# A change to a kernel

A Trainium2 kernel in raw Bass. Each change is traced through the code before it is run; then its result is given, and at the end why.

## The inputs

From the reference program:

~~~python
D_MODEL = 1024
BATCH = 1
SEQ = 256
DEPTH = 2
N_A_LAYERS = DEPTH // 2
N_B_LAYERS = DEPTH - N_A_LAYERS
QB = 128
DA_HEAD_DIM = 64
DA_HEADS = D_MODEL // (2 * DA_HEAD_DIM)
DA_QK = DA_HEADS * 2 * DA_HEAD_DIM
DA_V = DA_HEADS * 2 * DA_HEAD_DIM
DA_IN = 2 * DA_QK + DA_V + DA_V
LAMBDA_INIT = tuple(0.8 - 0.6 * math.exp(-0.3 * l) for l in range(N_A_LAYERS))
SB_HEAD_DIM = 64
SB_HEADS = D_MODEL // SB_HEAD_DIM
SB_W = SB_HEADS * SB_HEAD_DIM
SB_IN = SB_W + SB_W
ROPE_THETA = 500000.0
ROT_DIM = DA_HEAD_DIM // 4
RMS_EPS = 1e-6
N_AB_LAYERS = (DEPTH + 1) // 2
N_C_LAYERS = DEPTH // 2
M_HEADS = 4
M_QK_DIM = 64
M_V_DIM = 128
M_CHUNK = 64
GATE_SOFTCAP = 15.0
G_HEADS = 4
G_K_DIM = 128
G_V_DIM = 128
G_CHUNK = 64
SHORT_CONV = 4
C_HEADS = 8
C_K_DIM = D_MODEL // C_HEADS
C_V_DIM = D_MODEL // C_HEADS
C_CHUNK = 32
D_FF = 2816
FFN_CONV = 3
EPS = 1e-6
M_QK = M_HEADS * M_QK_DIM
M_V = M_HEADS * M_V_DIM
G_QK = G_HEADS * G_K_DIM
G_V = G_HEADS * G_V_DIM
def setup_inputs(seed=0):
    out = dict(first_inputs(seed))
    for name, value in second_inputs(seed + 1).items():
        if name != "x":
            out[name + "_2"] = value
    return out
def setup_inputs(seed=0):
    import zlib
    import numpy as np
    out = dict(_drawn_inputs(seed))
    spreads = {}
    factors = {'a_q_norm': 3.567,
     'a_k_norm': 3.083,
     'a_lk2': 8.0,
     'a_subln': 2.781,
     'kv_norm': 4.094,
     'b_norm': 3.904,
     'norm_gains_2': 3.275,
     'ab_m_norm_2': 8.0,
     'ab_g_a_log_2': 8.0,
     'ab_g_dt_bias_2': 3.098,
     'ab_g_norm_2': 8.0,
     'c_lb_logits_2': 8.0,
     'c_norm_2': 8.0,
     'ffn_conv_b_2': 8.0}
    for name, (base, spread) in spreads.items():
        noise = np.random.default_rng([zlib.crc32(name.encode()), seed]).standard_normal(out[name].shape)
        drawn = base * np.exp(spread * noise) if base else spread * noise
        out[name] = __import__('jax').numpy.asarray(drawn.astype(out[name].dtype))
    for name, factor in factors.items():
        out[name] = (out[name] * factor).astype(out[name].dtype)
    return out
~~~

## The kernel

This version passes the check below. Parts that the changes do not touch are left out, as marked.

~~~python
import math
import numpy as np
import concourse.bass as bass
from concourse import mybir
F32 = mybir.dt.float32
F32R = mybir.dt.float32r
I32 = mybir.dt.int32
ALU = mybir.AluOpType
ACT = mybir.ActivationFunctionType
AX = mybir.AxisListType
P = 128
D = 1024
S = 256
ST = S // P
KT = D // P
NC = 512
EPS = 1e-6
DA_HEADS, DA_DIM = 8, 64
SB_HEADS, SB_DIM = 16, 64
M_HEADS, G_HEADS, C_HEADS = 4, 4, 8
D_FF = 2816
FT = D_FF // P
LAMBDA_INIT = 0.8 - 0.6 * math.exp(-0.3 * 0)
ROPE_THETA, ROT = 500000.0, 16
LEVELS = [1, 2, 4, 8, 16, 32, 64]
NEG = -1.0e30
SCR = 13312
AB_MQK, AB_MV, AB_MO, AB_MG, AB_GQKV, AB_GG, AB_GAB = 0, 512, 1024, 1536, 1544, 3080, 3592
ROW = {}
def _rows():
    at = 0
    for name, n in [("a_norm", 8), ("kv_norm", 8), ("b_norm", 8), ("subln", 1), ("n00", 8), ("n02", 8),
                    ("n10", 8), ("n12", 8), ("m_norm", 4), ("g_norm", 4), ("c_norm", 8), ("lb", 16),
                    ("conv_m", 16)]:
        ROW[name] = at
        at += n
    assert at <= P
    ROW["conv_g"] = P
    for l in range(2):
        for i, name in enumerate(("tap0", "tap1", "tap2", "bias")):
            ROW[f"{name}_{l}"] = (2 + 2 * l + i // 2) * P + (i % 2) * 2 * FT
_rows()
ROW_COUNTS = [105, 48, 88, 88, 88, 88]
CONST = {}
def _const():
    at = 0
    for name, n in [("ident", P), ("upper", P), ("after", P), ("sb_neg", P), ("neg_ones", P), ("ones", P),
                    ("causal_neg", P), ("sb_mask", 3 * P), ("sb_bias", 3 * P), ("levels", P * len(LEVELS)),
                    ("cos", ST * ROT // 2), ("sin", ST * ROT // 2), ("select", 4 * P)]:
        CONST[name] = (at, n)
        at += n
    return at
N_CONST = _const()
# ... lines 54 to 56 left out
    def put(name, value):
        at, n = CONST[name]
        t[:, at:at + n] = value
# ... lines 60 to 72 left out
    half = ROT // 2
# ... lines 74 to 82 left out
class Count:
    def __init__(self, nc, name, all_counts):
        self.sem, self.name, self.a, self.b = nc.alloc_semaphore(name), name, 0, 0
        all_counts.append(self)
    def now(self):
        return (self, self.a, self.b)
def before(token):
    return (token[0], token[1] - token[2], token[2])
class Queue:
    def __init__(self, prog, eng, name):
        self.prog, self.eng, self.count, self.seen = prog, eng, Count(prog.nc, name, prog.counts), {}
    def wait(self, *tokens):
        for t in tokens:
            if t is None:
                continue
            if isinstance(t, list):
                self.wait(*t)
                continue
            c, a, b = t
            if b == 0 and a <= 0:
                continue
            if any(bb == b and aa >= a for aa, bb in self.seen.get(c, ())):
                continue
            self.seen.setdefault(c, []).append((a, b))
            if self.prog.dry:
                continue
            assert a >= 1, (c.name, a, b)
            self.eng.wait_ge(c.sem, a + self.prog.i * b if b else a)
    def __call__(self, make, *tokens, inc=None, by=1):
        self.wait(*tokens)
        c = inc or self.count
        if not self.prog.dry:
            make().then_inc(c.sem, by)
        c.a += by
        return c.now()
    def many(self, makes, *tokens, inc=None):
        self.wait(*tokens)
        c = inc or self.count
        if not self.prog.dry:
            for m in makes[:-1]:
                m()
            makes[-1]().then_inc(c.sem, 1)
        c.a += 1
        return c.now()
class Program:
    def __init__(self, nc):
        self.nc, self.counts, self.dry, self.i = nc, [], False, 0
        self.pe = Queue(self, nc.tensor, "pe_done")
        self.act = Queue(self, nc.scalar, "act_done")
        self.dve = Queue(self, nc.vector, "dve_done")
        self.pool = Queue(self, nc.gpsimd, "pool_done")
        self.sp = Queue(self, nc.sync, "sp_dma")
        self.queues = [self.pe, self.act, self.dve, self.pool, self.sp]
    def counter(self, name):
        return Count(self.nc, name, self.counts)
    def loop(self, n, body, state):
        start = [(c, c.a) for c in self.counts]
        seen = [{k: list(v) for k, v in q.seen.items()} for q in self.queues]
        self.dry = True
        end = body(0, state)
        self.dry = False
        step = {c: c.a - a for c, a in start}
        for c, a in start:
            c.a, c.b = a, step[c]
        for q, s in zip(self.queues, seen):
            q.seen = {k: list(v) for k, v in s.items()}
        state = {k: (t[0], t[1] - step[t[0]], step[t[0]]) for k, t in end.items()}
        with self.nc.Fori(0, n) as i:
            self.i = i
            body(i, state)
        self.i = 0
        for c, a in start:
            assert c.a == a + step[c]
            c.a, c.b = a + n * step[c], 0
        for q, s in zip(self.queues, seen):
            q.seen = s
        return {k: (t[0], t[0].a - (step[t[0]] - (t[1] - dict(start)[t[0]])), 0) for k, t in end.items()}
def build(nc, a, out, table):
    g = Program(nc)
    pe, act, dve, pool, sp = g.pe, g.act, g.dve, g.pool, g.sp
    def sb(name, *shape, dt=F32):
        return nc.alloc_sbuf_tensor(name, [P, *shape], dt)
    half = KT // 2
    piece = half * NC
    raw = [sb(f"raw{i}", piece) for i in range(2)]
    w_hi = [sb(f"w_hi{i}", piece, dt=F32R) for i in range(2)]
    w_lo = [sb(f"w_lo{i}", piece, dt=F32R) for i in range(2)]
    x_res = sb("x_res", ST, D)
    normed = sb("normed", ST, D)
    big = sb("big", 4 * ST * D)
    feat = sb("feat", 16, S)
    scr_at = nc.sbuf_base
    scr = sb("scr", SCR)
    def over_scr(name, at, *shape):
        return nc.alloc_sbuf_tensor_at(name, [P, *shape], F32R, offset=scr_at + 4 * at)
    u_t = (sb("u_hi", KT, S, dt=F32R), over_scr("u_lo", SCR - 2048, KT, S))
    u2_t = (sb("u2_hi", KT, S, dt=F32R), over_scr("u2_lo", SCR - 4096, KT, S))
    y_t = (u2_t[0], u_t[1])
    hid = [(over_scr(f"hid_hi{i}", 2048 + i * 2 * S, S), over_scr(f"hid_lo{i}", 2048 + (2 * i + 1) * S, S))
           for i in range(2)]
    const = sb("const", N_CONST)
    cols = sb("cols", 6 * P)
    post_gain = feat[:, 0:4, :].rearrange("p a b -> p (a b)")
    qk_gain = sb("qk_gain", 2, DA_DIM)
    lam_in = sb("lam_in", 4, DA_DIM)
    small = sb("small", 640)
    psum = nc.alloc_psum_tensor("psum", [P, 8, NC], F32)
    def c_(name, lo=0, hi=None):
        at, n = CONST[name]
        return const[:, at + lo:at + (n if hi is None else hi)]
    def col(name, j=0, tile=None):
        k = ROW[name]
        return cols[:, bass.ds(k + j, 1)] if not isinstance(j, int) else cols[:, k + j:k + j + 1]
    def view(buf, at, *dims):
        n = 1
        for d in dims:
            n *= d
        v = buf[:, at:at + n]
        if len(dims) == 1:
            return v
        names = "abcd"[:len(dims)]
        return v.rearrange(f"p ({' '.join(names)}) -> p {' '.join(names)}",
                           **{m: d for m, d in zip(names[1:], dims[1:])})
    small_at = [0]
    def tiny(*dims):
        n = int(np.prod(dims))
        v = view(small, small_at[0], *dims)
        small_at[0] += n
        assert small_at[0] <= 640
        return v
    ident = c_("ident")
    def mm(o, lhs, rhs, start=True, stop=True, loose=False):
        kw = {"skip_group_check": True} if loose else {}
        return lambda: nc.tensor.matmul(o, lhs, rhs, start=start, stop=stop, **kw)
    arrived = [g.counter(f"arrived{i}") for i in range(2)]
    hi_split = [g.counter(f"hi_split{i}") for i in range(2)]
    lo_split = [g.counter(f"lo_split{i}") for i in range(2)]
    used = [g.counter(f"used{i}") for i in range(2)]
    plan = []
    turn = {"prepared": 0, "taken": 0}
    bank_free = {b: [] for b in range(8)}
    def chunk_pieces(w, c0):
        w3 = w.rearrange("(k p) n -> p k n", p=P)
        return [(lambda r, i=i: [(view(r, 0, half, NC), w3[:, i * half:(i + 1) * half, c0:c0 + NC])], piece)
                for i in range(2)]
    def prepare(cut=None):
        if cut is None:
            if not plan:
                return
            cut = plan.pop(0)
        cut, width = cut
        s = turn["prepared"] % 2
        turn["prepared"] += 1
        for dst, src in cut(raw[s]):
            here = sp(lambda: nc.sync.dma_start(dst, src), hi_split[s].now(), lo_split[s].now(),
                      inc=arrived[s], by=16)
        h = act(lambda: nc.scalar.activation(w_hi[s][:, 0:width], raw[s][:, 0:width], ACT.Copy),
                here, used[s].now(), inc=hi_split[s])
        dve(lambda: nc.vector.tensor_tensor(w_lo[s][:, 0:width], raw[s][:, 0:width],
                                            w_hi[s][:, 0:width].bitcast(F32), ALU.subtract), h, inc=lo_split[s])
    def take():
        s = turn["taken"] % 2
        turn["taken"] += 1
        return s, [hi_split[s].now(), lo_split[s].now()]
    def mm3(o, lhs, rhs, start, stop):
        (lh, ll), (rh, rl) = lhs, rhs
        return [mm(o, lh, rh, start, False, True), mm(o, lh, rl, False, False, True),
                mm(o, ll, rh, False, stop, True)]
    def tr(o, src, n=P):
        return lambda: nc.tensor.transpose(o, src, ident[0:n, 0:n])
    in_x, in_const, in_rows, in_gain, in_first = (g.counter(n) for n in
                                                  ("in_x", "in_const", "in_rows", "in_gain", "in_first"))
    def fetch(dst, src, inc):
        return act(lambda: nc.scalar.dma_start(dst, src), inc=inc, by=16)
    x_here = fetch(x_res[:, :, :], a["x"].rearrange("b (t p) n -> p (b t) n", p=P), in_x)
    const_here = fetch(const[:, :], table, in_const)
    rows = [view(scr, i * P, P) for i in range(6)]
    def as_rows(src):
        return src.rearrange("(r c) -> r c", c=P)
    def put_rows(name, src, n):
        k = ROW[name]
        fetch(rows[k // P][k % P:k % P + n, :], as_rows(src), in_rows)
# ... lines 265 to 282 left out
    def across(src):
        return src.rearrange("(a n) -> a n", a=1).broadcast_to([P, src.shape[0]])
# ... lines 285 to 289 left out
    for i, src in enumerate((a["ab_m_gate_bias_2"][0, 0, :], a["ab_m_gate_bias_2"][0, 1, :],
                             a["ab_g_dt_bias_2"][0, :], a["ab_g_a_log_2"][0, :])):
        fetch(gate_col[0:4, i:i + 1], src.rearrange("(n a) -> n a", a=1), in_gain)
    gains_here = in_gain.now()
    def pipelined(n, stages, between=lambda step: None):
        for step in range(n + len(stages) - 1):
            for s in reversed(range(len(stages))):
                if 0 <= step - s < n:
                    stages[s](step - s)
            between(step)
    def chunk_steps(kind, src_t, ready, finish, pair):
        banks = [2 * pair, 2 * pair + 1]
        for i in range(2):
            s, here = take()
            prepare()
            hi, lo = (view(w[s], 0, half, NC) for w in (w_hi, w_lo))
            toks = []
            for b in range(2):
                ops = []
                for kk in range(half):
                    k = i * half + kk
                    if kind == "tokens":
                        ops += mm3(psum[:, banks[b], :], [u[:, k, b * P:(b + 1) * P] for u in src_t],
                                   (hi[:, kk, :], lo[:, kk, :]), k == 0, k == KT - 1)
                    else:
                        for f in (2 * b, 2 * b + 1):
                            fs = slice(f * P, (f + 1) * P)
                            ops += mm3(psum[:, banks[b], (f % 2) * S:(f % 2 + 1) * S],
                                       (hi[:, kk, fs], lo[:, kk, fs]), [u[:, k, :] for u in src_t],
                                       k == 0 and f % 2 == 0, k == KT - 1)
                toks.append(pe.many(ops, here, ready, bank_free[banks[b]] if i == 0 else None,
                                    inc=used[s] if b == 1 else None))
            if i == 0:
                yield
        for b, t in zip(banks, finish(banks, toks)):
            bank_free[b] = t
        yield
    def chunk(kind, src_t, ready, finish, pair):
        for _ in chunk_steps(kind, src_t, ready, finish, pair):
            pass
    waiting = []
    def fill(n=1):
        while n and waiting:
            if next(waiting[0], "over") == "over":
                waiting.pop(0)
            else:
                n -= 1
    def rstd_of(sums, n, ready, dst):
        t = dve(lambda: nc.vector.tensor_scalar(dst, sums, 1.0 / n, EPS, ALU.mult, ALU.add), ready)
        t = act(lambda: nc.scalar.activation(dst, dst, ACT.Sqrt), t)
        return dve(lambda: nc.vector.reciprocal(dst, dst), t)
    def to_features(src, ready, dsts, *more, banks=(4, 5, 6, 7)):
        done = []
        for kk in range(KT // 2):
# ... lines 344 to 361 left out
    def last_of(tokens):
        best = {}
        for c, v, b in tokens:
            if c not in best or best[c][1] < v:
                best[c] = (c, v, b)
        return list(best.values())
    def norm_features(ready, dsts, free):
        sums, rstd = tiny(ST), tiny(ST)
        sq = [act(lambda: nc.scalar.activation(normed[:, 0, :], x_res[:, 0, :], ACT.Square,
                                               accum_out=sums[:, 0:1]), ready, free),
              act(lambda: nc.scalar.activation(normed[:, 1, :], x_res[:, 1, :], ACT.Square,
                                               accum_out=sums[:, 1:2]))]
        r = rstd_of(sums, D, sq, rstd)
        n = [act(lambda: nc.scalar.activation(normed[:, 0, :], x_res[:, 0, :], ACT.Copy, scale=rstd[:, 0:1]), r),
             dve(lambda: nc.vector.tensor_scalar(normed[:, 1, :], x_res[:, 1, :], rstd[:, 1:2], None, ALU.mult), r)]
        return to_features(normed, n, [(dst, lambda k, gain=gain: col(gain, k)) for dst, gain in dsts], cols_here)
    def ffn_pieces(l, j):
        w_up = a["ffn_w_up_2"][l, :, :].rearrange("(k p) n -> p k n", p=P)
        def cut(first):
            return slice(first + j * P, first + (j + 1) * P) if isinstance(j, int) else bass.ds(j * P + first, P)
        up = (lambda r: [(view(r, i * KT * P, KT, P), w_up[:, :, cut(i * D_FF)]) for i in range(2)], 2 * KT * P)
        down = (lambda r: [(r[:, 0:D], a["ffn_w_down_2"][l, cut(0), :])], D)
        return up, down
    def several(w, first, n):
        return [p for c in range(n) for p in chunk_pieces(w, first + c * NC)]
    def ffn_plan(l):
        u, d = zip(*(ffn_pieces(l, j) for j in range(FT)))
        return [u[0], u[1], d[0], u[2]] + [d[FT - 3], u[FT - 1], d[FT - 2], d[FT - 1]]
    wa, wkv, wb = a["a_w_in"][0, :, :], a["w_kv"], a["b_w_in"][0, :, :]
    wab, wc = a["ab_w_in_2"][0, :, :], a["c_w_in_2"][0, :, :]
    plan += several(wa, 0, 8) + several(a["a_w_out"][0, :, :], 0, 2)
    plan += several(wkv, 0, 2) + several(wb, 0, 2) + several(wkv, D, 2) + several(wb, D, 2)
    plan += several(a["b_w_out"][0, :, :], 0, 2)
    plan += several(wab, AB_GQKV, 3) + several(wab, AB_MQK, 3) + several(wab, AB_GG, 1)
# ... lines 396 to 408 left out
    t = act(lambda: nc.scalar.activation(lam_e, lam_s, ACT.Exp), t)
    t = dve(lambda: nc.vector.tensor_tensor(neg_lam, lam_e[:, 1:2], lam_e[:, 0:1], ALU.subtract), t)
    t = dve(lambda: nc.vector.tensor_scalar(neg_lam, neg_lam, LAMBDA_INIT, None, ALU.subtract), t)
    lam_here = dve(lambda: nc.vector.tensor_scalar(sub_gain, col("subln"), 1.0 - LAMBDA_INIT, None, ALU.mult),
                   cols_here)
    u_here = norm_features(x_here, [(u_t, "a_norm")], None)
    proj = view(big, 0, ST, 4 * D)
    def empty_tokens(dst):
        def finish(banks, toks):
            e0 = act(lambda: nc.scalar.activation(dst[:, 0], psum[:, banks[0], :], ACT.Copy), toks[0])
            e1 = dve(lambda: nc.vector.tensor_copy(dst[:, 1], psum[:, banks[1], :]), toks[1])
            done.extend([e0, e1])
            return [e0], [e1]
        done = []
        return finish, done
    prepare()
    got = []
    for c in range(8):
        finish, done = empty_tokens(proj[:, :, c * NC:(c + 1) * NC])
        got.append(done)
        steps = chunk_steps("tokens", u_t, u_here, finish, 0 if c > 4 else c % 2)
        if c < 4:
            for _ in steps:
                pass
        else:
            waiting.append(steps)
    got_qk = [t for d in got[0:4] for t in d]
# ... lines 436 to 441 left out
    for t in range(ST):
        qk = proj[:, t, 0:2 * D].rearrange("p (g d) -> p g d", d=DA_DIM)
        s = act(lambda t=t, qk=qk: nc.scalar.activation(qk_sq[t], qk, ACT.Square), got_qk)
        s = dve(lambda t=t: nc.vector.tensor_reduce(qk_sum[:, t, :], qk_sq[t], AX.X, ALU.add), s)
        r = rstd_of(qk_sum[:, t, :], DA_DIM, s, qk_rstd[:, t, :])
        n = dve(lambda t=t, qk=qk: nc.vector.tensor_tensor(
            qk, qk, qk_rstd[:, t, :].unsqueeze(2).broadcast_to([P, groups, DA_DIM]), ALU.mult), r)
        fill()
        for m in range(2):
            part = qk[:, m * 16:(m + 1) * 16, :]
            n2 = pool(lambda part=part, m=m: nc.gpsimd.tensor_tensor(
                part, part, qk_gain[:, m:m + 1, :].broadcast_to([P, 16, DA_DIM]), ALU.mult), n, gains_here)
        t1, t2 = qk[:, :, 0:8], qk[:, :, 8:16]
        cs = c_("cos", t * 8, t * 8 + 8).unsqueeze(1).broadcast_to([P, groups, 8])
        sn = c_("sin", t * 8, t * 8 + 8).unsqueeze(1).broadcast_to([P, groups, 8])
        for i, (x, w) in enumerate(((t1, cs), (t2, sn), (t1, sn), (t2, cs))):
            m = dve(lambda i=i, x=x, w=w: nc.vector.tensor_tensor(rope[:, i], x, w, ALU.mult), n2, const_here)
        r1 = dve(lambda: nc.vector.tensor_tensor(t1, rope[:, 0], rope[:, 1], ALU.subtract), m)
        r2 = dve(lambda: nc.vector.tensor_tensor(t2, rope[:, 2], rope[:, 3], ALU.add), m)
        fill()
        for q in range(4):
            b = 4 + q
            tt = pe.many([tr(psum[:, b, j * P:(j + 1) * P], proj[:, t, (4 * q + j) * P:(4 * q + j + 1) * P])
                          for j in range(4)], r2, n2, bank_free[b])
            dst = feat[:, 4 * q:4 * q + 4, t * P:(t + 1) * P]
            src = psum[:, b, :].rearrange("p (j t) -> p j t", j=4)
            if q % 2:
                w = act(lambda dst=dst, src=src: nc.scalar.activation(dst, src, ACT.Copy), tt)
            else:
                w = dve(lambda dst=dst, src=src: nc.vector.tensor_copy(dst, src), tt)
            bank_free[b] = [w]
            qk_written.append(w)
# ... lines 474 to 486 left out
    for b in range(2, 8):
        pe.wait(bank_free[b])
    def a_scores(h):
        for c in range(2):
            r = slice(64 * c, 64 * c + 64)
            sc = sets[h % 2]
            st["score", h] = pe.many([mm(sc[:, c, 0:P], qt[r, h, 0:P], kt[r, h, 0:P]),
                                      mm(sc[:, c, P:3 * P], qt[r, h, P:S], kt[r, h, 0:S])],
                                     qk_written, st.get(("prob", h - 2)))
    def a_softmax(h):
        z, sc = h % 2, sets[h % 2]
        diag = sc.rearrange("p c (j n) -> p c j n", n=P)[:, :, 0:3:2, :]
# ... lines 499 to 504 left out
        for t in range(ST):
            for c in range(2):
                st["prob", h] = act(lambda t=t, c=c: nc.scalar.activation(
                    probs[z][:, c, tile_cols[t]], sc[:, c, tile_cols[t]], ACT.Exp, bias=peak[z][:, t, c:c + 1],
                    scale=scale, accum_out=denom[z][:, t, c:c + 1]), m, st.get(("mix", h - 2)))
    def a_mix(h):
        z = h % 2
        i_ = dve(lambda: nc.vector.reciprocal(inv[z], denom[z]), st["prob", h])
# ... lines 513 to 521 left out
        st["turned", h] = pe.many([tr(bt[:, j * P:(j + 1) * P], mixed[z][:, j * P:(j + 1) * P]) for j in range(3)],
                                  st["mix", h], st.get(("turn_out", h - 1)))
        st["turn_out", h] = act(lambda: nc.scalar.activation(mixed_t[z], bt[:, 0:3 * P], ACT.Copy), st["turned", h],
                                st.get(("value", h - 2)))
    def a_values(h):
        z, vh = h % 2, slice(h * P, (h + 1) * P)
        st["value", h] = pe.many([mm(bo[:, 0:P], mixed_t[z][:, 0:P], v_tok[:, 0, vh]),
                                  mm(bo[:, P:S], mixed_t[z][:, P:2 * P], v_tok[:, 0, vh], True, False),
                                  mm(bo[:, P:S], mixed_t[z][:, 2 * P:3 * P], v_tok[:, 1, vh], False, True)],
                                 st["turn_out", h], v_here, st.get(("out", h - 1)))
        st["out", h] = dve(lambda: nc.vector.tensor_copy(o_tok[:, :, vh], bo[:, 0:S].rearrange(
            "p (t n) -> p t n", t=ST)), st["value", h])
    pipelined(DA_HEADS, [a_scores, a_softmax, a_mix, a_values], lambda step: fill(step % 2))
    fill(99)
    o_here = st["out", DA_HEADS - 1]
    for b in range(2, 8):
        bank_free[b] = [o_here]
    def silu_of(dst, src, *ready):
        return act(lambda: nc.scalar.activation(dst, src, ACT.Silu), *ready)
    def head_norm(o, heads, ready, sq):
        sums, rstd = tiny(ST, heads), tiny(ST, heads)
        s = pool(lambda: nc.gpsimd.tensor_tensor(sq, o, o, ALU.mult), ready)
        s = dve(lambda: nc.vector.tensor_reduce(sums, sq, AX.X, ALU.add), s)
        r = rstd_of(sums, P, s, rstd)
        return dve(lambda: nc.vector.tensor_tensor(
            o, o, rstd.unsqueeze(3).broadcast_to([P, ST, heads, P]), ALU.mult), r)
# ... lines 548 to 554 left out
    def add_projection(src_t, ready):
        done = []
        for c in range(2):
            def finish(banks, toks, c=c):
                for t in range(ST):
                    dst = x_res[:, t, c * NC:(c + 1) * NC]
                    done.append(dve(lambda dst=dst, t=t: nc.vector.tensor_tensor(dst, psum[:, banks[t], :], dst,
                                                                                 ALU.add), toks[t]))
                return [done[-2]], [done[-1]]
            chunk("tokens", src_t, ready, finish, c)
        return done[-1]
    x_here = add_projection(y_t, y_here)
    u_here = norm_features(x_here, [(u_t, "kv_norm"), (u2_t, "b_norm")], None)
    def empty_features(dst, scale=1.0):
        def finish(banks, toks):
            src = [psum[:, b, :].rearrange("p (f t) -> p f t", f=2) for b in banks]
            e0 = act(lambda: nc.scalar.activation(dst[:, 0:2, :], src[0], ACT.Copy, scale=scale), toks[0])
            e1 = dve(lambda: nc.vector.tensor_scalar(dst[:, 2:4, :], src[1], scale, None, ALU.mult), toks[1])
            done.extend([e0, e1])
            return [e0], [e1]
        done = []
        return finish, done
    v_tok, gate = view(big, 0, ST, D), view(big, ST * D, ST, D)
    o_tok = view(big, 2 * ST * D, ST, D)
    qk_here, v_here, g_here = [], [], []
    for c in range(4):
        to = (kt if c < 2 else qt)[:, 4 * (c % 2):4 * (c % 2) + 4, :]
        finish, done = empty_features(to, 1.0 if c < 2 else SB_DIM ** -0.5)
        chunk("features", u_t if c < 2 else u2_t, u_here, finish, c % 2)
        qk_here += done
    for c in range(4):
        to = (v_tok if c < 2 else gate)[:, :, (c % 2) * NC:(c % 2 + 1) * NC]
        finish, done = empty_tokens(to)
        waiting.append(chunk_steps("tokens", u_t if c < 2 else u2_t, u_here, finish, 0))
        (v_here if c < 2 else g_here).append(done)
    soft = [view(scr, i * 768, 2, 384) for i in range(2)]
    work = [view(scr, 1536 + i * 768, 2, 384) for i in range(2)]
# ... lines 592 to 596 left out
    def pair_bcast(name):
        return c_(name).unsqueeze(1).broadcast_to([P, 2, 384])
    def b_scores(hp):
        for c in range(2):
            r = slice(64 * c, 64 * c + 64)
            zz = sb_z[hp % 2]
            st["score", hp] = pe.many([mm(zz[:, c, 0:S], kt[r, hp, 0:P], qt[r, hp, :], True, False),
                                       mm(zz[:, c, S:384], kt[r, hp, P:S], qt[r, hp, P:S], False, True)],
                                      qk_here, st.get(("log", hp - 2)))
    def b_softplus(hp):
        i, zz = hp % 2, sb_z[hp % 2]
        e = act(lambda: nc.scalar.activation(work[i], zz, ACT.Abs), st["score", hp], st.get(("soft", hp - 2)))
        e = act(lambda: nc.scalar.activation(work[i], work[i], ACT.Exp, scale=-1.0), e)
        e = act(lambda: nc.scalar.activation(work[i], work[i], ACT.Ln, bias=1.0), e)
        d = dve(lambda: nc.vector.scalar_tensor_tensor(soft[i], zz, 0.0, work[i], ALU.max, ALU.add), e,
                st.get(("sum", hp - 2)))
        st["soft", hp] = dve(lambda: nc.vector.tensor_tensor(soft[i], soft[i], pair_bcast("sb_mask"), ALU.mult), d)
    def b_sticks(hp):
        i, zz = hp % 2, sb_z[hp % 2]
        for c in range(2):
            st["sum", hp] = pe.many([mm(zz[:, c, :], c_("sb_neg"), soft[i][:, c, :], False, False, True),
                                     mm(zz[:, c, P:S], c_("neg_ones"), soft[i][:, c, S:384], False, True, True)],
                                    st["soft", hp])
        st["log", hp] = dve(lambda: nc.vector.scalar_tensor_tensor(
            stick[i], zz, 0.0, pair_bcast("sb_bias"), ALU.min, ALU.add), st["sum", hp], st.get(("value", hp - 2)))
        st["stick", hp] = act(lambda: nc.scalar.activation(stick[i], stick[i], ACT.Exp), st["log", hp])
    def b_values(hp):
        i, bank = hp % 2, 2 + hp % 2
        for c in range(2):
            vh = slice((2 * hp + c) * 64, (2 * hp + c) * 64 + 64)
            o0, o1 = (psum[:, bank, t * P + c * 64:t * P + c * 64 + 64] for t in range(ST))
            st["value", hp] = pe.many([mm(o0, stick[i][:, c, 0:P], v_tok[:, 0, vh]),
                                       mm(o1, stick[i][:, c, P:S], v_tok[:, 0, vh], True, False),
                                       mm(o1, stick[i][:, c, S:384], v_tok[:, 1, vh], False, True)],
                                      st["stick", hp], v_here[0], v_here[1], st.get(("out", hp - 2)))
        st["out", hp] = dve(lambda: nc.vector.tensor_copy(o_tok[:, :, hp * P:(hp + 1) * P], psum[:, bank, 0:S].rearrange(
            "p (t n) -> p t n", t=ST)), st["value", hp])
    pipelined(SB_HEADS // 2, [b_scores, b_softplus, b_sticks, b_values],
              lambda step: fill(2 if step < 2 else step % 2))
    fill(99)
    g_here = silu_of(gate, gate, g_here)
    y_here = [dve(lambda t=t: nc.vector.tensor_tensor(normed[:, t, :], o_tok[:, t, :], gate[:, t, :], ALU.mult),
                  st["out", SB_HEADS // 2 - 1], g_here) for t in range(ST)]
    for b in range(2, 8):
        bank_free[b] = [st["out", SB_HEADS // 2 - 1]]
    y_here = to_features(normed, y_here, [(y_t, None)])
    x_here = add_projection(y_t, y_here)
    mix = view(scr, 0, ST, D)
    gain_in = g.counter("gain_in")
    def fetch_gain(layer, which, ready):
        return pool(lambda: nc.gpsimd.dma_start(post_gain, across(a["norm_gains_2"][layer, which, :])), ready,
                    inc=gain_in, by=16)
    def mix_out(src_t, ready, layer):
        gain = fetch_gain(layer, 1, ready)
        got = []
        for c in range(2):
            finish, done = empty_tokens(mix[:, :, c * NC:(c + 1) * NC])
            chunk("tokens", src_t, ready, finish, c)
            got += done
        return add_normed(mix, last_of(got), gain, normed)
    def add_normed(src, ready, gain, sq):
# ... lines 658 to 666 left out
        return d
    conv_done = [g.counter(f"conv{i}") for i in range(2)]
    hid_hi = [g.counter(f"hid_hi{i}") for i in range(2)]
    hid_lo = [g.counter(f"hid_lo{i}") for i in range(2)]
    down_used = [g.counter(f"down_used{i}") for i in range(2)]
    def ffn(l, x_here):
        u_here = norm_features(x_here, [(u_t, f"n{l}2")], None)
        gain = fetch_gain(l, 3, x_here)
        conv = [view(scr, i * 512, 2, S) for i in range(2)]
        silu = [view(scr, 1024 + i * S, S) for i in range(2)]
        prod = [view(scr, 1536 + i * S, S) for i in range(2)]
        for b in range(8):
            pe.wait(bank_free[b])
        def up(j, s, following):
            w, here = take()
            prepare(following)
            hi, lo = (view(v[w], 0, 2, KT, P) for v in (w_hi, w_lo))
            p = pe.many([m for i in range(2) for k in range(KT)
                         for m in mm3(psum[:, s, i * S:(i + 1) * S], (hi[:, i, k, :], lo[:, i, k, :]),
                                      [u[:, k, :] for u in u_t], k == 0, k == KT - 1)],
                        here, u_here, conv_done[s].now(), inc=used[w])
            for i in range(2):
                e = act(lambda i=i: nc.scalar.activation(
                    conv[s][:, i, :], psum[:, s, i * S:(i + 1) * S], ACT.Identity,
                    scale=col(f"tap2_{l}", j + i * FT), bias=col(f"bias_{l}", j + i * FT)),
                    p, hid_lo[s].now())
            d = [e, e]
            for tap in (1, 0):
                back = 2 - tap
                for i in range(2):
                    d[i] = dve(lambda i=i, back=back, tap=tap: nc.vector.scalar_tensor_tensor(
                        conv[s][:, i, back:], psum[:, s, i * S:(i + 1) * S - back], col(f"tap{tap}_{l}", j + i * FT),
                        conv[s][:, i, back:], ALU.mult, ALU.add), d[i],
                        inc=conv_done[s] if (tap, i) == (0, 1) else None)
            e = act(lambda: nc.scalar.activation(silu[s], conv[s][:, 0, :], ACT.Silu), d[0], hid_lo[s].now())
            m = dve(lambda: nc.vector.tensor_tensor(prod[s], silu[s], conv[s][:, 1, :], ALU.mult), e, d[1],
                    hid_hi[s].now())
            e = act(lambda: nc.scalar.activation(hid[s][0][:, :], prod[s], ACT.Copy), m, down_used[s].now(),
                    inc=hid_hi[s])
            dve(lambda: nc.vector.tensor_tensor(hid[s][1][:, :], prod[s], hid[s][0][:, :].bitcast(F32),
                                                ALU.subtract), e, down_used[s].now(), inc=hid_lo[s])
        def down(s, following, first=False, last=False):
            w, here = take()
            prepare(following)
            ops = [m for t in range(ST) for n in range(2)
                   for m in mm3(psum[:, 4 + 2 * t + n, :], [h[:, t * P:(t + 1) * P] for h in hid[s]],
                                [v[w][:, n * NC:(n + 1) * NC] for v in (w_hi, w_lo)], first, last)]
            pe.many(ops[:-1], here, hid_hi[s].now(), hid_lo[s].now(), inc=down_used[s])
            return pe.many(ops[-1:], inc=used[w])
        up(0, 0, None)
        up(1, 1, None)
        down(0, None, first=True)
        def steps(i, st):
            j = i * 2
            up(j + 2, 0, ffn_pieces(l, j + 1)[1])
            down(1, ffn_pieces(l, j + 3)[0])
            up(j + 3, 1, ffn_pieces(l, j + 2)[1])
            down(0, ffn_pieces(l, j + 4)[0])
            return {}
        g.loop(FT // 2 - 2, steps, {})
        up(FT - 2, 0, None)
        down(1, None)
        up(FT - 1, 1, None)
        down(0, None)
        done = down(1, None, last=True)
        for s in range(2):
            bank_free[s] = [conv_done[s].now()]
        out_ps = psum[:, 4:8, :].rearrange("p (t b) n -> p t (b n)", t=ST)
        x_here = add_normed(out_ps, done, gain, normed)
        for b in range(4, 8):
            bank_free[b] = [x_here]
        return x_here
    u_here = norm_features(x_here, [(u_t, "n00")], None)
    gate_w = view(feat[:, :, :].rearrange("p k s -> p (k s)"), 0, KT, 16)
    gw_here = g.counter("gate_weights")
    w3 = wab.rearrange("(k p) n -> p k n", p=P)
    pool(lambda: nc.gpsimd.dma_start(gate_w[:, :, 0:8], w3[:, :, AB_MG:AB_MG + 8]), x_here, inc=gw_here, by=16)
    gw = pool(lambda: nc.gpsimd.dma_start(gate_w[:, :, 8:16], w3[:, :, AB_GAB:AB_GAB + 8]), inc=gw_here, by=16)
    cv = feat
    v1 = view(big, 0, ST, M_HEADS, P + 1)
# ... lines 747 to 762 left out
    R_A, R_ENM, R_G, R_B, R_C, R_T, R_U, R_V, R_I, R_X, R_Y = range(11)
    R_W = R_T
    def rw(k):
        return row[0:4, k, :]
# ... lines 767 to 807 left out
    def gc(kind, t, h):
        return gcol[:, kind, t, h:h + 1]
    def conv_chunk(tiles, taps, stride, base, pair):
        def finish(banks, toks):
            out_t, last_tap = [], []
            srcs = [psum[:, banks[f // 2], (f % 2) * S:(f % 2 + 1) * S] for f in range(4)]
            for f, src in enumerate(srcs):
                dst = cv[:, tiles + f, :]
                last_tap.append(act(lambda dst=dst, src=src, f=f: nc.scalar.activation(
                    dst, src, ACT.Copy, scale=col(taps, 3 * stride + base + f)), toks[f // 2], gates_taken))
            out_t = [last_tap[f // 2 * 2 + 1] for f in range(4)]
            for tap in (2, 1, 0):
                back = 3 - tap
                for f, src in enumerate(srcs):
                    dst = cv[:, tiles + f, :]
                    out_t[f] = dve(lambda dst=dst, src=src, f=f, back=back, tap=tap: nc.vector.scalar_tensor_tensor(
                        dst[:, back:], src[:, 0:S - back], col(taps, tap * stride + base + f), dst[:, back:],
                        ALU.mult, ALU.add), out_t[f])
            done.append(silu_of(cv[:, tiles:tiles + 4, :], cv[:, tiles:tiles + 4, :], out_t[3]))
            return [out_t[1]], [out_t[3]]
        done = []
# ... lines 829 to 831 left out
        steps, done = conv_chunk(4 + 4 * n, "conv_g", 12, 4 * n, n % 2)
        for _ in steps:
# ... lines 834 to 837 left out
    def v1_finish(banks, toks):
        e = [act(lambda: nc.scalar.activation(v1[:, 0, :, 0:P], psum[:, banks[0], :].rearrange(
            "p (h n) -> p h n", n=P), ACT.Copy), toks[0]),
            dve(lambda: nc.vector.tensor_copy(v1[:, 1, :, 0:P], psum[:, banks[1], :].rearrange(
                "p (h n) -> p h n", n=P)), toks[1])]
        vs.extend(e)
        return [e[0]], [e[1]]
    vs = []
    waiting.append(chunk_steps("tokens", u_t, u_here, v1_finish, 0))
    finish, og = empty_tokens(o_gate)
    waiting.append(chunk_steps("tokens", u_t, u_here, finish, 0))
    finish, gg = empty_tokens(g_gate)
    waiting.append(chunk_steps("tokens", u_t, u_here, finish, 0))
    fill(99)
    og = act(lambda: nc.scalar.activation(o_gate, o_gate, ACT.Sigmoid), og)
    gg = silu_of(g_gate, g_gate, gg)
    def row_bcast(kind, h, dst):
        return mm(dst, c_("select", h * P, (h + 1) * P)[0:4, :], rw(kind))
    dm = view(scr, 0, M_HEADS, 384)
# ... lines 857 to 923 left out
    def blk(j):
        return slice((j % 2) * P, (j % 2 + 1) * P)
# ... lines 926 to 958 left out
    def level_mask(i):
        at, _ = CONST["levels"]
        return const[:, at + i * P:at + (i + 1) * P].unsqueeze(1).broadcast_to([P, 8, P])
    def b8(b):
        return psum[:, b:b + 2, :].rearrange("p b (j n) -> p (b j) n", n=P)
# ... lines 964 to 1022 left out
    u_here = norm_features(x_here, [(u_t, "n10")], None)
# ... lines 1024 to 1043 left out
        to, got = (fe, fgot) if c < 2 else (cq, qgot)
        finish, done = empty_features(to[:, 4 * (c % 2):4 * (c % 2) + 4, :])
# ... lines 1046 to 1048 left out
    for c in range(4):
        to = (ci if c < 2 else cg)[:, :, (c % 2) * NC:(c % 2 + 1) * NC]
        finish, done = empty_tokens(to)
        waiting.append(chunk_steps("tokens", u_t, u_here, finish, 0))
        (vgot if c < 2 else ggot).append(done)
    d = dve(lambda: nc.vector.tensor_scalar(fe, fe, -40.0, None, ALU.max), last_of(fgot))
# ... lines 1055 to 1084 left out
    def masked(j0, mask, p, quad, *tokens):
        src = psum[:, quad:quad + 2, :].rearrange("p b (j n) -> p (b j) n", n=P)
        return dve(lambda: nc.vector.copy_predicated(
            att[:, j0:j0 + 8, :], mask.bitcast(I32).unsqueeze(1).broadcast_to([P, 8, P]), src), p, *tokens)
    step = 0
# ... lines 1090 to 1136 left out
        ops = []
# ... lines 1138 to 1146 left out
        src = psum[:, bks[0]:bks[0] + 2, :].rearrange("p b (j n) -> p (b j) n", n=P)
# ... lines 1148 to 1160 left out
    w = sp(lambda: nc.sync.dma_start(out.rearrange("b (t p) n -> p (b t) n", p=P), x_res[:, :, :]), x_here,
           inc=out_done, by=16)
    sp.wait(w)
_INS = ["x", "a_norm", "a_w_in", "a_w_out", "a_q_norm", "a_k_norm", "a_lq1", "a_lk1", "a_lq2", "a_lk2", "a_subln",
        "kv_norm", "w_kv", "b_norm", "b_w_in", "b_w_out", "norm_gains_2", "ab_w_in_2", "ab_conv_m_2",
# ... lines 1166 to 1168 left out
def kernel(**inputs):
# ... lines 1170 to 1173 left out
    for name in _INS:
        arr = np.ascontiguousarray(inputs[name])
        arrays[f"in_{name}"] = arr
        aps[name] = nc.dram_tensor(f"in_{name}", arr.shape, mybir.dt.from_np(arr.dtype), kind="ExternalInput").ap()
    tab = constant_table()
    arrays["in_table"] = tab
    table = nc.dram_tensor("in_table", tab.shape, F32, kind="ExternalInput").ap()
    out = nc.dram_tensor("out_x", (1, S, D), F32, kind="ExternalOutput").ap()
# ... lines 1182 to 1185 left out
~~~

## The check

Each version is built for the chip and then run in the instruction-level simulator with its race detector on. The run must end, and the outputs must be finite and agree with the reference within bounds. A version can fail by a data race, a semaphore race, a deadlock, NaN or inf, wrong values, a read of memory that it has not written, or a refusal by the build. The simulator fills memory that was never written with NaN and refuses most reads of bytes that still belong to an earlier tile. The race detector takes semaphore waits and drains, with what follows from them, as order. Queue order serves between TensorE's matmuls and transposes, except in the row-tile case below; on another engine it does not order a compute instruction's write after an earlier compute instruction's read, whatever the distance. It also counts as data races, when nothing orders them, two engines on one PSUM bank and 32-partition quadrant, reads included; two matmuls from different row tiles of one tiling mode into one bank and quadrant; and two Pool instructions in which different Q7 cores both read or both write the same 16 partitions, the cores being counted from each operand's start partition. A wait on an engine's compute instruction covers its earlier compute instructions. Most reads of SBUF or PSUM bytes last written under another tensor's name are refused, padding included.

## Change 1, to the kernel above

~~~diff
--- before.py
+++ after.py
@@ -24,6 +24,9 @@
 ROPE_THETA, ROT = 500000.0, 16
 LEVELS = [1, 2, 4, 8, 16, 32, 64]
 NEG = -1.0e30
+PK = 2
+PIECE = PK * NC
+RAW, SPLIT, AHEAD = 6, 3, 2
 SCR = 13312
 AB_MQK, AB_MV, AB_MO, AB_MG, AB_GQKV, AB_GG, AB_GAB = 0, 512, 1024, 1536, 1544, 3080, 3592
 ROW = {}
@@ -162,11 +165,9 @@
     pe, act, dve, pool, sp = g.pe, g.act, g.dve, g.pool, g.sp
     def sb(name, *shape, dt=F32):
         return nc.alloc_sbuf_tensor(name, [P, *shape], dt)
-    half = KT // 2
-    piece = half * NC
-    raw = [sb(f"raw{i}", piece) for i in range(2)]
-    w_hi = [sb(f"w_hi{i}", piece, dt=F32R) for i in range(2)]
-    w_lo = [sb(f"w_lo{i}", piece, dt=F32R) for i in range(2)]
+    raw = [sb(f"raw{i}", PIECE) for i in range(RAW)]
+    w_hi = [sb(f"w_hi{i}", PIECE, dt=F32R) for i in range(SPLIT)]
+    w_lo = [sb(f"w_lo{i}", PIECE, dt=F32R) for i in range(SPLIT)]
     x_res = sb("x_res", ST, D)
     normed = sb("normed", ST, D)
     big = sb("big", 4 * ST * D)
@@ -214,36 +215,38 @@
     def mm(o, lhs, rhs, start=True, stop=True, loose=False):
         kw = {"skip_group_check": True} if loose else {}
         return lambda: nc.tensor.matmul(o, lhs, rhs, start=start, stop=stop, **kw)
-    arrived = [g.counter(f"arrived{i}") for i in range(2)]
-    hi_split = [g.counter(f"hi_split{i}") for i in range(2)]
-    lo_split = [g.counter(f"lo_split{i}") for i in range(2)]
-    used = [g.counter(f"used{i}") for i in range(2)]
+    arrived = [g.counter(f"arrived{i}") for i in range(RAW)]
+    hi_split = [g.counter(f"hi_split{i}") for i in range(RAW)]
+    lo_split = [g.counter(f"lo_split{i}") for i in range(RAW)]
+    used = [g.counter(f"used{i}") for i in range(SPLIT)]
     plan = []
     turn = {"prepared": 0, "taken": 0}
     bank_free = {b: [] for b in range(8)}
     def chunk_pieces(w, c0):
         w3 = w.rearrange("(k p) n -> p k n", p=P)
-        return [(lambda r, i=i: [(view(r, 0, half, NC), w3[:, i * half:(i + 1) * half, c0:c0 + NC])], piece)
-                for i in range(2)]
+        return [(lambda r, k=k: [(view(r, 0, PK, NC), w3[:, k:k + PK, c0:c0 + NC])], PIECE)
+                for k in range(0, KT, PK)]
     def prepare(cut=None):
         if cut is None:
             if not plan:
                 return
             cut = plan.pop(0)
         cut, width = cut
-        s = turn["prepared"] % 2
+        r, s = turn["prepared"] % RAW, turn["prepared"] % SPLIT
         turn["prepared"] += 1
-        for dst, src in cut(raw[s]):
-            here = sp(lambda: nc.sync.dma_start(dst, src), hi_split[s].now(), lo_split[s].now(),
-                      inc=arrived[s], by=16)
-        h = act(lambda: nc.scalar.activation(w_hi[s][:, 0:width], raw[s][:, 0:width], ACT.Copy),
-                here, used[s].now(), inc=hi_split[s])
-        dve(lambda: nc.vector.tensor_tensor(w_lo[s][:, 0:width], raw[s][:, 0:width],
-                                            w_hi[s][:, 0:width].bitcast(F32), ALU.subtract), h, inc=lo_split[s])
-    def take():
-        s = turn["taken"] % 2
+        for dst, src in cut(raw[r]):
+            here = sp(lambda: nc.sync.dma_start(dst, src), hi_split[r].now(), lo_split[r].now(),
+                      inc=arrived[r], by=16)
+        h = act(lambda: nc.scalar.activation(w_hi[s][:, 0:width], raw[r][:, 0:width], ACT.Copy),
+                here, used[s].now(), inc=hi_split[r])
+        dve(lambda: nc.vector.tensor_tensor(w_lo[s][:, 0:width], raw[r][:, 0:width],
+                                            w_hi[s][:, 0:width].bitcast(F32), ALU.subtract), h, inc=lo_split[r])
+    def take(following=None):
+        r, s = turn["taken"] % RAW, turn["taken"] % SPLIT
         turn["taken"] += 1
-        return s, [hi_split[s].now(), lo_split[s].now()]
+        here = [hi_split[r].now(), lo_split[r].now()]
+        prepare(following)
+        return s, here
     def mm3(o, lhs, rhs, start, stop):
         (lh, ll), (rh, rl) = lhs, rhs
         return [mm(o, lh, rh, start, False, True), mm(o, lh, rl, False, False, True),
@@ -299,15 +302,14 @@
             between(step)
     def chunk_steps(kind, src_t, ready, finish, pair):
         banks = [2 * pair, 2 * pair + 1]
-        for i in range(2):
+        for i in range(KT // PK):
             s, here = take()
-            prepare()
-            hi, lo = (view(w[s], 0, half, NC) for w in (w_hi, w_lo))
+            hi, lo = (view(w[s], 0, PK, NC) for w in (w_hi, w_lo))
             toks = []
             for b in range(2):
                 ops = []
-                for kk in range(half):
-                    k = i * half + kk
+                for kk in range(PK):
+                    k = i * PK + kk
                     if kind == "tokens":
                         ops += mm3(psum[:, banks[b], :], [u[:, k, b * P:(b + 1) * P] for u in src_t],
                                    (hi[:, kk, :], lo[:, kk, :]), k == 0, k == KT - 1)
@@ -319,7 +321,7 @@
                                        k == 0 and f % 2 == 0, k == KT - 1)
                 toks.append(pe.many(ops, here, ready, bank_free[banks[b]] if i == 0 else None,
                                     inc=used[s] if b == 1 else None))
-            if i == 0:
+            if i < KT // PK - 1:
                 yield
         for b, t in zip(banks, finish(banks, toks)):
             bank_free[b] = t
@@ -379,14 +381,17 @@
         w_up = a["ffn_w_up_2"][l, :, :].rearrange("(k p) n -> p k n", p=P)
         def cut(first):
             return slice(first + j * P, first + (j + 1) * P) if isinstance(j, int) else bass.ds(j * P + first, P)
-        up = (lambda r: [(view(r, i * KT * P, KT, P), w_up[:, :, cut(i * D_FF)]) for i in range(2)], 2 * KT * P)
+        kh = KT // 2
+        up = [(lambda r, k=k: [(view(r, i * kh * P, kh, P), w_up[:, k:k + kh, cut(i * D_FF)]) for i in range(2)],
+               2 * kh * P) for k in (0, kh)]
         down = (lambda r: [(r[:, 0:D], a["ffn_w_down_2"][l, cut(0), :])], D)
-        return up, down
+        return up + [down]
     def several(w, first, n):
         return [p for c in range(n) for p in chunk_pieces(w, first + c * NC)]
     def ffn_plan(l):
-        u, d = zip(*(ffn_pieces(l, j) for j in range(FT)))
-        return [u[0], u[1], d[0], u[2]] + [d[FT - 3], u[FT - 1], d[FT - 2], d[FT - 1]]
+        t = [ffn_pieces(l, j) for j in range(FT)]
+        return ([*t[0][:2], *t[1][:2], t[0][2], *t[2][:2]] +
+                [t[FT - 3][2], *t[FT - 1][:2], t[FT - 2][2], t[FT - 1][2]])
     wa, wkv, wb = a["a_w_in"][0, :, :], a["w_kv"], a["b_w_in"][0, :, :]
     wab, wc = a["ab_w_in_2"][0, :, :], a["c_w_in_2"][0, :, :]
     plan += several(wa, 0, 8) + several(a["a_w_out"][0, :, :], 0, 2)
@@ -421,7 +426,8 @@
             return [e0], [e1]
         done = []
         return finish, done
-    prepare()
+    for _ in range(AHEAD):
+        prepare()
     got = []
     for c in range(8):
         finish, done = empty_tokens(proj[:, :, c * NC:(c + 1) * NC])
@@ -446,7 +452,7 @@
         r = rstd_of(qk_sum[:, t, :], DA_DIM, s, qk_rstd[:, t, :])
         n = dve(lambda t=t, qk=qk: nc.vector.tensor_tensor(
             qk, qk, qk_rstd[:, t, :].unsqueeze(2).broadcast_to([P, groups, DA_DIM]), ALU.mult), r)
-        fill()
+        fill(2)
         for m in range(2):
             part = qk[:, m * 16:(m + 1) * 16, :]
             n2 = pool(lambda part=part, m=m: nc.gpsimd.tensor_tensor(
@@ -458,7 +464,7 @@
             m = dve(lambda i=i, x=x, w=w: nc.vector.tensor_tensor(rope[:, i], x, w, ALU.mult), n2, const_here)
         r1 = dve(lambda: nc.vector.tensor_tensor(t1, rope[:, 0], rope[:, 1], ALU.subtract), m)
         r2 = dve(lambda: nc.vector.tensor_tensor(t2, rope[:, 2], rope[:, 3], ALU.add), m)
-        fill()
+        fill(2)
         for q in range(4):
             b = 4 + q
             tt = pe.many([tr(psum[:, b, j * P:(j + 1) * P], proj[:, t, (4 * q + j) * P:(4 * q + j + 1) * P])
@@ -531,7 +537,7 @@
                                  st["turn_out", h], v_here, st.get(("out", h - 1)))
         st["out", h] = dve(lambda: nc.vector.tensor_copy(o_tok[:, :, vh], bo[:, 0:S].rearrange(
             "p (t n) -> p t n", t=ST)), st["value", h])
-    pipelined(DA_HEADS, [a_scores, a_softmax, a_mix, a_values], lambda step: fill(step % 2))
+    pipelined(DA_HEADS, [a_scores, a_softmax, a_mix, a_values], lambda step: fill(1))
     fill(99)
     o_here = st["out", DA_HEADS - 1]
     for b in range(2, 8):
@@ -574,6 +580,7 @@
             return [e0], [e1]
         done = []
         return finish, done
+    act(lambda: nc.scalar.preload_act_table_set("natural_log_exp_and_others"))
     v_tok, gate = view(big, 0, ST, D), view(big, ST * D, ST, D)
     o_tok = view(big, 2 * ST * D, ST, D)
     qk_here, v_here, g_here = [], [], []
@@ -632,7 +639,7 @@
         st["out", hp] = dve(lambda: nc.vector.tensor_copy(o_tok[:, :, hp * P:(hp + 1) * P], psum[:, bank, 0:S].rearrange(
             "p (t n) -> p t n", t=ST)), st["value", hp])
     pipelined(SB_HEADS // 2, [b_scores, b_softplus, b_sticks, b_values],
-              lambda step: fill(2 if step < 2 else step % 2))
+              lambda step: fill(4 if step < 2 else 1))
     fill(99)
     g_here = silu_of(gate, gate, g_here)
     y_here = [dve(lambda t=t: nc.vector.tensor_tensor(normed[:, t, :], o_tok[:, t, :], gate[:, t, :], ALU.mult),
@@ -678,13 +685,16 @@
         for b in range(8):
             pe.wait(bank_free[b])
         def up(j, s, following):
-            w, here = take()
-            prepare(following)
-            hi, lo = (view(v[w], 0, 2, KT, P) for v in (w_hi, w_lo))
-            p = pe.many([m for i in range(2) for k in range(KT)
-                         for m in mm3(psum[:, s, i * S:(i + 1) * S], (hi[:, i, k, :], lo[:, i, k, :]),
-                                      [u[:, k, :] for u in u_t], k == 0, k == KT - 1)],
-                        here, u_here, conv_done[s].now(), inc=used[w])
+            for part in range(2):
+                w, here = take(following[part])
+                hi, lo = (view(v[w], 0, 2, KT // 2, P) for v in (w_hi, w_lo))
+                ops = []
+                for i in range(2):
+                    for kk in range(KT // 2):
+                        k = part * KT // 2 + kk
+                        ops += mm3(psum[:, s, i * S:(i + 1) * S], (hi[:, i, kk, :], lo[:, i, kk, :]),
+                                   [u[:, k, :] for u in u_t], (i, k) == (0, 0), k == KT - 1)
+                p = pe.many(ops, here, u_here, conv_done[s].now(), inc=used[w])
             for i in range(2):
                 e = act(lambda i=i: nc.scalar.activation(
                     conv[s][:, i, :], psum[:, s, i * S:(i + 1) * S], ACT.Identity,
@@ -698,6 +708,8 @@
                         conv[s][:, i, back:], psum[:, s, i * S:(i + 1) * S - back], col(f"tap{tap}_{l}", j + i * FT),
                         conv[s][:, i, back:], ALU.mult, ALU.add), d[i],
                         inc=conv_done[s] if (tap, i) == (0, 1) else None)
+            return d
+        def gated(s, d):
             e = act(lambda: nc.scalar.activation(silu[s], conv[s][:, 0, :], ACT.Silu), d[0], hid_lo[s].now())
             m = dve(lambda: nc.vector.tensor_tensor(prod[s], silu[s], conv[s][:, 1, :], ALU.mult), e, d[1],
                     hid_hi[s].now())
@@ -705,30 +717,31 @@
                     inc=hid_hi[s])
             dve(lambda: nc.vector.tensor_tensor(hid[s][1][:, :], prod[s], hid[s][0][:, :].bitcast(F32),
                                                 ALU.subtract), e, down_used[s].now(), inc=hid_lo[s])
-        def down(s, following, first=False, last=False):
-            w, here = take()
-            prepare(following)
+        def down(s, following=None, first=False, last=False):
+            w, here = take(following)
             ops = [m for t in range(ST) for n in range(2)
                    for m in mm3(psum[:, 4 + 2 * t + n, :], [h[:, t * P:(t + 1) * P] for h in hid[s]],
                                 [v[w][:, n * NC:(n + 1) * NC] for v in (w_hi, w_lo)], first, last)]
             pe.many(ops[:-1], here, hid_hi[s].now(), hid_lo[s].now(), inc=down_used[s])
             return pe.many(ops[-1:], inc=used[w])
-        up(0, 0, None)
-        up(1, 1, None)
-        down(0, None, first=True)
+        none = (None, None)
+        gated(0, up(0, 0, none))
+        d = up(1, 1, none)
+        down(0, first=True)
+        gated(1, d)
         def steps(i, st):
-            j = i * 2
-            up(j + 2, 0, ffn_pieces(l, j + 1)[1])
-            down(1, ffn_pieces(l, j + 3)[0])
-            up(j + 3, 1, ffn_pieces(l, j + 2)[1])
-            down(0, ffn_pieces(l, j + 4)[0])
+            for s in range(2):
+                j = i * 2 + (2 + s)
+                d = up(j, s, (ffn_pieces(l, j - 1)[2], ffn_pieces(l, j + 1)[0]))
+                down(1 - s, ffn_pieces(l, j + 1)[1])
+                gated(s, d)
             return {}
         g.loop(FT // 2 - 2, steps, {})
-        up(FT - 2, 0, None)
-        down(1, None)
-        up(FT - 1, 1, None)
-        down(0, None)
-        done = down(1, None, last=True)
+        for s in range(2):
+            d = up(FT - 2 + s, s, none)
+            down(1 - s)
+            gated(s, d)
+        done = down(1, last=True)
         for s in range(2):
             bank_free[s] = [conv_done[s].now()]
         out_ps = psum[:, 4:8, :].rearrange("p (t b) n -> p t (b n)", t=ST)
~~~

### Trace

1. Hunks in order.
- Constants: `PIECE` = 1024, `RAW, SPLIT, AHEAD = 6, 3, 2`.
- Buffers: six `raw`, three `w_hi`, three `w_lo`, 1024 words each.
- Counters: `arrived`, `hi_split`, `lo_split` go by raw slot, `used` by split slot. `take` now calls `prepare`.
- `chunk_steps`: four pieces of two k-tiles, four yields.
- `ffn_pieces`: two up pieces and one down piece. `ffn_plan` is rewritten for them.
- Two priming `prepare()` calls.
- `fill` counts change in the qk loop, the a pipeline and the b pipeline.
- A new `act(...)` around `preload_act_table_set`.
- `up` runs in two parts with start flag `(i, k) == (0, 0)`. `gated` is split off and issued after `down`.

2. Space. Old: 6 × 2048 words. New: 12 × 1024 words. Both are 49152 bytes per partition. Semaphores rise from 8 to 21, small against the 256 on the core, of which some are reserved.

3. Ring reuse. Take n prepares piece n+2, with r = (n+2)%6 and s = (n+2)%3.
- Split slot s last held piece n−1. Its matmuls were issued with `inc=used[s]` before take n, so `used[s].now()` covers them. The DVE write of `w_lo[s]` waits on `h`, which follows from that wait.
- Is the ACT overwrite of `w_hi[s]` ordered after the DVE read of `w_hi[s]` for piece n−1? The matmuls of n−1 waited on `lo_split[r].now()` in `here`, and `used[s]` follows them. In `chunk_steps` the increment sits on the b = 1 group, and the Trainium skill, "TensorE: Matmul & The Clock Gate", states that matmuls complete in program order.
- The DMA into `raw[r]` waits on `hi_split[r]` and `lo_split[r]` of piece n−4, its only readers. In `take`, `here` is read for r = n%6 before `prepare` touches slot (n+2)%6, a different counter.
- An up piece has two DMAs on `arrived[r]`, and `here` is the token of the second, the full 32. The next DMA on that counter waits for the splits that follow it.

4. FFN order by hand. Pieces are taken as u0a u0b u1a u1b d0, then per j = 2..19 uja ujb d(j−1), then u20a u20b d19 u21a u21b d20 d21.
- The plan head is u0a u0b u1a u1b d0 u2a u2b. The five takes before the loop prepare u1a, u1b, d0, u2a, u2b.
- j = 2: take u2a prepares d1, take u2b prepares u3a, take d1 prepares u3b. j = 11 prepares d10, u12a, u12b. j = 19 (i = 8, s = 1) prepares d18, u20a, u20b.
- After the loop, the takes pop `t[FT-3][2]` = d19, u21a, u21b, d20, d21, then in layer 0 two pieces of the next stage. This matches the order taken.
- A trip holds six takes, a multiple of 6 and of 3, so slots repeat each trip. The dry pass also advances `turn` by six, which leaves both residues unchanged. The plan is not popped inside the loop, since every `following` is given.
- Symbolic j = i*2 + 2 + s reaches `bass.ds` in `cut` and `col`, for both slices.

5. PSUM flags in `up`. Only the first matmul into bank s, columns 0:256, has start. It clears the written-bits of the whole bank on all quadrants, as the Trainium skill, "PSUM — Partial Sum Buffer", describes. The i = 1, k = 0 matmul finds columns 256:512 clear and overwrites. Part 1 accumulates onto both halves. No other group starts in bank s meanwhile: `down` uses banks 4..7. `mm3` passes `skip_group_check`. Shapes: `view(r, i*512, 4, 128)` fills 1024 words, and `hi[:, i, kk, :]` holds k = part·4 + kk.

6. `gated` after `down`. `down(1 - s)` waits on `hid_hi[1-s]` and `hid_lo[1-s]` from `gated(1-s)`, issued one half-step earlier. `gated(s)` writes `hid[s]` after `down_used[s].now()`, which covers the down of tile j−2 except its last matmul; that one comes before the matmuls of `up(j, s)`, on which `d` depends. `conv[s]` is rewritten after `hid_lo[s].now()`, which follows `e`, then `m`, then the Silu. At the end `gated(1)` precedes `down(1, last=True)`. Every wait names a token issued earlier in program order, so no cycle arises. Across trips the tokens come from `now()` with step b, and each threshold in the first trip is at least 1, because `gated(0)`, `gated(1)` and `down(0)` ran before. Is `down_used[1]` zero in layer 0? It is waited on in `gated(1)` for s = 1 in the body, after `down(1)` in the same trip, so a = 1.

7. `fill` in the qk loop. One chunk takes four steps. t = 0 runs c = 4, t = 1 runs c = 5, as one `fill()` pair did before with two steps. Both v chunks are issued before the a pipeline, provided v occupies chunks 4 and 5; the definition of `v_here` is in left-out lines. In the a pipeline, `fill(1)` over 11 steps covers the 8 steps of c = 6, 7 in banks 0, 1.

8. `fill` in the b pipeline. Steps 0 and 1 give 4 each and finish both v chunks before `b_values(0)` at step 3, so `v_here[0]` and `v_here[1]` are filled. Steps 2..9 run the two gate chunks. Pair 0 uses banks 0, 1, while `b_values` uses banks 2, 3. In the later phase the waiting chunks are drained by `fill(99)`. The fills after line 1054 are left out, and whether `vgot` is filled before its use cannot be seen.

9. Accumulation spread over more yields. A waiting chunk holds banks 0, 1 open across four steps. The printed pipeline stages use banks 2 and above: `bank_free[b]` is handled for `range(2, 8)`. `b_sticks` accumulates without start into `zz`, whose bank is not 0 or 1 by that range; its definition is left out.

10. The preload. `Queue.__call__` runs `make().then_inc(c.sem, 1)` on the return value of `preload_act_table_set` and counts one on `act_done`. Its neighbours are the ACT instructions of `to_features` before and a `prepare` Copy after; it touches no tensor. The Trainium skill, "ScalarE: Activation LUTs", states that the table load is a real ACT instruction and that `natural_log_exp_and_others` holds exp and ln. It does not say whether this builder call returns an instruction that accepts an increment. If it does, the count stays right and later waits on `act_done` are met. That is builder behaviour not shown, so no verdict rests on it.

11. Weighing. The ring, the FFN order, the loop periodicity and the flags all close. The riskiest new access is the ACT write of `w_hi[s]` over a three-slot ring while DVE and PE read it, closed by `here, used[s].now()` in `prepare`. Open risks lie in unseen parts: the return value of the preload call, which could give a build refusal, and the left-out fills in the last mixer. The forecast is a pass.

Verdict before the run: it passes the check (chance of passing: 62 in 100).

### Result

The version failed with a semaphore race.

~~~text
SemaphoreRace: Activation (I-1666) increments semaphore 101:act_done from 99 to 100 and is not ordered after DVE (I-1620)'s wait for it >= 87, which can be met by Activation (I-1615) (incremented it to 84), Activation (I-1616) (incremented it to 85), Activation (I-1617) (incremented it to 86), Activation (I-1618) (incremented it to 87) and also by Activation (I-1615) (incremented it to 84), Activation (I-1616) (incremented it to 85), Activation (I-1617) (incremented it to 86) and this update: on hardware the wait may pass after either.
~~~

## Trying a fix

The message says that I-1666's step of act_done, 99 to 100, may stand in for I-1618's, 86 to 87, and release I-1620 early. I-1666 is likely the preload: to_features, partly left out, likely issues four ACT copies per feature pair and destination group, so 84..87 begin a run of sixteen ending at 99. The added `act(lambda: nc.scalar.preload_act_table_set(...))` comes next, with no token. Ordinary ACT updates count as ordered: the second Square in `norm_features` also has no token, and that version passed. The table load evidently lacks that order. Its increment belongs off act_done. Waiting on u_here would order it after earlier waits. Nothing consumes its completion, so a bare call suffices. No other preload is printed.

~~~diff
--- before.py
+++ after.py
@@ -581,5 +581,5 @@
         done = []
         return finish, done
-    act(lambda: nc.scalar.preload_act_table_set("natural_log_exp_and_others"))
+    nc.scalar.preload_act_table_set("natural_log_exp_and_others")
     v_tok, gate = view(big, 0, ST, D), view(big, ST * D, ST, D)
     o_tok = view(big, 2 * ST * D, ST, D)
~~~

The preload stays at its place in the ACT queue but no longer touches act_done, so 100 becomes the next counted ACT instruction's value and no wait can be met by the table load. It writes no tensor and nothing waits on it. No space or semaphore is added. The remaining risk is a fault hidden behind this one, in the FFN ring or in the left-out fills, or a misread of I-1666. A pass is more likely than not. Chance of passing: 77 in 100.

The patched version passed the check.

The run confirms that taking the preload off `act_done` removes the race, and that no second fault lay behind it for the check; the patched version was not run on a chip. The patch cures the fault, adds no wait, and keeps the preload at its place in the ACT stream. It gives up only a completion count that nothing reads. The reading of the `to_features` copies remains a guess at left-out lines, and the `u_here` alternative was not run.

## Why change 1 failed

The rule comes from the message and the checker's treatment of counts: for a wait for at least a count, an increment that it did not count is safe when ordered after the wait, or after the increments that the wait counted. The preload had neither order. Before the change, the printed increments of `act_done` rode on activations, and a wait on one covers the earlier ones.

Harm on a chip is unsettled. The Trainium skill, "PSUM — Partial Sum Buffer", states that an increment on a sequencer instruction can fire while earlier engine work is in flight. "ScalarE: Activation LUTs" calls the table load a real engine instruction, and the code does not show how the preload's increment is lowered.

The trace in hindsight. Step 10 reached the line and released it: "If it does, the count stays right and later waits on `act_done` are met." It checked the total and the waits after the preload, and never asked whether the increment could meet an earlier wait. The printed code showed the opening: the call has no tokens, touches no tensor, and still increments the semaphore that DVE reads as proof that activations have finished. Step 11 then ranked the line only as a possible build refusal, and the build accepted it.

Steps 3, 4 and 5, which carry the ring, the FFN order and the PSUM flags, hold. The left-out fills that step 8 left open are unchanged in the patched version, which passed.

To carry over. When an added instruction, even one that computes nothing, such as a table preload, goes through a wrapper that increments the engine's shared completion counter, check for each wait that does not count its increment that the increment is ordered after that wait, or after the increments that the wait counts. If it is an engine instruction, as here, and nothing waits on it, it needs no increment.
